# A change to a kernel

A Trainium2 kernel in Tile for eight cores. Each change is traced through the code before it is run; then its result is given, and at the end why.

## The inputs

From the reference program:

~~~python
D_MODEL = 1024
BATCH = 1
SEQ = 512
DEPTH = 2
N_GROUPS = 4
GROUP_WIDTH = D_MODEL // N_GROUPS
D_MIX = N_GROUPS * GROUP_WIDTH
HEAD_DIM = 64
N_HEADS_G = GROUP_WIDTH // HEAD_DIM
RWKV_LORA = 32
RWKV_DECAY_SCALE = math.exp(-0.5)
RWKV_LNX_EPS = 64e-5
RWKV_IN = 3 * GROUP_WIDTH + 2 * RWKV_LORA
RWKV_COLS = RWKV_IN + GROUP_WIDTH
BRANCH_COLS = 4 * GROUP_WIDTH
W_IN_COLS = RWKV_COLS + 3 * BRANCH_COLS
CONV_WIDTH = 3
MOBA_BLOCK = 256
MOBA_TOPK = 3
MOBA_QBLOCK = 128
RET_CHUNK = 128
REL_BUCKETS = 32
REL_MAX_DIST = 128
NORM_EPS = 1e-6
kernel_name = "hymba_style_rwkv7_conv_moba_retnet_hybrid"
_drawn_inputs = setup_float32
def setup_float32(seed: int = 0) -> dict:
    key = jax.random.key(0)
    ks = jax.random.split(key, 17)
    f32 = jnp.float32
    nrm = lambda k, shape: jax.random.normal(k, shape, f32)
    G, L = GROUP_WIDTH, RWKV_LORA
    return {
        "x": nrm(ks[0], (BATCH, SEQ, D_MODEL)),
        "norm_w": 1.0 + 0.02 * nrm(ks[1], (DEPTH, D_MODEL)),
        "w_in": nrm(ks[2], (DEPTH, D_MODEL, W_IN_COLS)) * D_MODEL ** -0.5,
        "w_out": nrm(ks[3], (DEPTH, D_MIX, D_MODEL)) * D_MIX ** -0.5,
        "rwkv_mu": jax.random.uniform(ks[4], (DEPTH, RWKV_IN), f32),
        "rwkv_w0": 0.5 * nrm(ks[5], (DEPTH, G)),
        "rwkv_w2": nrm(ks[6], (DEPTH, L, G)) * 0.5 * L ** -0.5,
        "rwkv_a0": 0.5 * nrm(ks[7], (DEPTH, G)),
        "rwkv_a2": nrm(ks[8], (DEPTH, L, G)) * 0.5 * L ** -0.5,
        "rwkv_k_k": 0.85 + 0.05 * nrm(ks[9], (DEPTH, G)),
        "rwkv_k_a": 1.0 + 0.05 * nrm(ks[10], (DEPTH, G)),
        "rwkv_r_k": 0.1 * nrm(ks[11], (DEPTH, N_HEADS_G, HEAD_DIM)),
        "rwkv_lnx_w": 1.0 + 0.02 * nrm(ks[12], (DEPTH, G)),
        "rwkv_lnx_b": 0.02 * nrm(ks[13], (DEPTH, G)),
        "conv_w": nrm(ks[14], (DEPTH, CONV_WIDTH, G)) * CONV_WIDTH ** -0.5,
        "rel_bias": 0.5 * nrm(ks[15], (REL_BUCKETS, N_HEADS_G)),
        "final_norm_w": 1.0 + 0.02 * nrm(ks[16], (D_MODEL,)),
    }
def setup_float32(seed=0):
    import zlib
    import numpy as np
    out = dict(_drawn_inputs(seed))
    spreads = {}
    factors = {'rwkv_k_k': 8.0,
     'rwkv_lnx_w': 6.953,
     'rwkv_lnx_b': 6.882,
     'final_norm_w': 8.165,
     'rel_bias': 3.522}
    for name, (base, spread) in spreads.items():
        noise = np.random.default_rng([zlib.crc32(name.encode()), seed]).standard_normal(out[name].shape)
        drawn = base * np.exp(spread * noise) if base else spread * noise
        out[name] = __import__('jax').numpy.asarray(drawn.astype(out[name].dtype))
    for name, factor in factors.items():
        out[name] = (out[name] * factor).astype(out[name].dtype)
    return out
def setup_inputs():
    return {k: jnp.asarray(v).astype(jnp.bfloat16) for k, v in setup_float32(0).items()}
~~~

## The kernel

This version passes the check below. Parts that the changes do not touch are left out, as marked.

~~~python
import math
import ml_dtypes
import numpy as np
import concourse.bass as bass
from concourse import mybir
bf = mybir.dt.bfloat16
f32 = mybir.dt.float32
ACT = mybir.ActivationFunctionType
OP = mybir.AluOpType
GROUPS = [list(range(8))]
T, D, L = 512, 1024, 2
C = 64
DECAY = math.exp(-0.5)
NEG = -1.0e30
NP_ = 14
(MU_R, MU_K, MU_V, MU_L, W0, A0, K_K, K_A, R_K, LNW, LNB, CW0, CW1, CW2) = range(NP_)
def input_shard_spec():
    hd = ("core_b", "hbm")
    return {
        "x": (None, ("core_a", "core_b", "hbm"), None),
        "rwkv_w0": (None, hd),
        "rwkv_w2": (None, None, hd),
# ... lines 23 to 32 left out
def _bucket(d):
    d = np.asarray(d)
    df = np.maximum(d, 1).astype(np.float32)
    large = 16 + (np.log(df / np.float32(16)) / np.float32(math.log(8.0)) * np.float32(16)).astype(np.int32)
    large = np.minimum(large, 31)
    return np.where(d < 16, d, large)
def _pack(parts, rows=128):
    offs, arrs, o = {}, [], 0
    for k, v in parts.items():
        offs[k] = (o, v.shape[1])
        arrs.append(v)
        o += v.shape[1]
    return offs, np.concatenate(arrs, 1).astype(ml_dtypes.bfloat16)
def _consts():
    eye = np.eye(128, dtype=np.float32)
    blk = np.zeros((128, 128), np.float32)
# ... lines 49 to 53 left out
    rw = {
# ... lines 55 to 58 left out
        "scanm": np.tile((np.arange(256) % 64 != 0).astype(np.float32), (128, 1)),
# ... lines 60 to 64 left out
    th = (1.0 / (10000.0 ** np.linspace(0.0, 1.0, 32, dtype=np.float32))).astype(np.float32)
# ... lines 66 to 68 left out
    at = {
        "flip": eye[::-1].copy(),
        "swp": swp,
        "cos": np.concatenate([np.ones((64, T)), cs], 0),
        "sin": np.concatenate([np.zeros((64, T)), sn], 0),
    }
# ... lines 75 to 82 left out
def _decay_tables():
    out = np.zeros((4, 128, T), np.float32)
    s = np.arange(128)[:, None]
    t = np.arange(T)[None, :]
    for h in range(4):
        lg = math.log(1.0 - 2.0 ** (-5.0 - h))
        out[h] = np.where(t >= s, np.exp(lg * np.maximum(t - s, 0)), 0.0)
    return out.reshape(512, T).astype(ml_dtypes.bfloat16)
def kernel(tc, ins, outs):
    nc = tc.nc
    V, S, G, PE = nc.vector, nc.scalar, nc.gpsimd, nc.tensor
    pid = nc.partition_id()
    (co, carr), (ro, rarr), (ao, aarr), oarr = _consts()
    NT = max(rarr.shape[1], aarr.shape[1])
# ... lines 97 to 110 left out
    SYNC = mybir.DependencyInfo(mybir.DependencyClass.Sync, mybir.DependencyReason.DATA)
    with contextlib.ExitStack() as es:
        pool = es.enter_context(tc.sbuf_pool(name="glob", bufs=1))
        dpool = es.enter_context(tc.tile_pool(name="dr", bufs=1, space=bass.MemoryType.DRAM))
        def sb(shape, dt, name):
            return pool.tile(shape, dt, name=name)
# ... lines 117 to 128 left out
        def load_nw(l, eng):
            src = ins["norm_w"][l] if l < 2 else ins["final_norm_w"]
            src = src[0:D]
            src = bass.AP(tensor=src.tensor, offset=src.offset, ap=[[512, 2], [0, 64], [1, 512]])
            return [eng.dma_start(out=nws[l][:], in_=src)]
# ... lines 134 to 136 left out
        K = {k: cst[:, o:o + n] for k, (o, n) in co.items()}
# ... lines 138 to 140 left out
        held = []
        def load_w(l, slots, eng, hold=False):
            wv = ins["w_in"][l].rearrange("(k p) c -> p k c", p=128)
            for q in slots:
                rwo = (0, None, 256, 1088, 512, 1344, 832, 1600, 1856)[q]
                ato = (2112, 3136, 2368, 3392, 2624, 3648, 2880, 3904, 2112)[q]
                if q == 1:
                    base = isat * (ato - 768) + isat * h64 + 768
                else:
                    base = h64 + isat * (ato - rwo) + rwo
                i = eng.dma_start(out=wts[l][:, :, q, :], in_=wv[:, :, bass.ds(base, 64)])
                if hold:
                    held.append(i)
        def load_wo(l):
            wov = ins["w_out"][l].rearrange("(a e c p) n -> e a p c n", a=2, e=2, c=4, p=64)
            for e in range(2):
                for a in range(2):
                    held.append(nc.sync.dma_start(out=wos[l][64 * e:64 * e + 64, 4 * a:4 * a + 4, :], in_=wov[e, a]))
# ... lines 159 to 174 left out
        def late_params():
            for p, v in ((K_K, "rwkv_k_k"), (K_A, "rwkv_k_a"), (LNW, "rwkv_lnx_w"), (LNB, "rwkv_lnx_b")):
                nc.gpsimd.dma_start(out=prow[:, p, :], in_=ins[v][:, :])
            nc.gpsimd.dma_start(out=prow[:, R_K, :], in_=ins["rwkv_r_k"][:, 0, :])
            nc.gpsimd.dma_start(out=prow[:, CW0:CW0 + 3, :], in_=ins["conv_w"][:, :, :])
            S.copy(lw[64:128, :, :], lw[0:64, :, :])
        dect = sb([128, 512], bf, "dect")
        bv = sb([1, 640], bf, "bv")
        bdram = dpool.tile([1, 640], bf, name="bdram")
# ... lines 184 to 188 left out
        cdg = [sb([128, 3, 128], bf, f"cdg{l}") for l in range(L)]
        rblk = [sb([128, 128], bf, f"rblk{l}") for l in range(L)]
        psb0 = tc.psum_pool(name="psb0", bufs=1)
        psb = psb0.__enter__()
        NOSYNC = mybir.DependencyInfo(mybir.DependencyClass.NoSync, mybir.DependencyReason.DATA)
        def prm_cols(psum, lo, hi, after=None):
            pps = psum([128, hi - lo, 2], bf)
            for i in range(lo, hi):
                for th in range(2):
                    m = PE.transpose(pps[64 * th:64 * th + 64, i - lo, :], prow[:, i, :], K["eye"][0:2, 0:2])
                    if after is not None and i == lo and th == 0:
                        tc.add_manual_dep(m.ins, after.ins.name, NOSYNC, reason="behind the first exchange")
            V.tensor_copy(prm[:, lo:hi, :], pps[:])
        def params(plc):
            prm_cols(lambda sh, dt: psb.tile(sh, dt, name="pps", tag="p3"), 0, A0 + 1, plc)
            V.tensor_scalar(omu[:], prm[:, 0:4, :], -1.0, 1.0, OP.mult, OP.add)
            V.tensor_scalar(hwa[:], prm[:, W0:A0 + 1, :], 0.5, None, OP.mult)
        def params2(psum):
            prm_cols(psum, A0 + 1, NP_)
            V.tensor_scalar(hka[:, 0, :], prm[:, K_A, :], 0.5, None, OP.mult)
            V.tensor_scalar(hka[:, 1, :], prm[:, K_A, :], -0.5, 1.0, OP.mult, OP.add)
        def warm(psum, n, rhs=None, after=None):
            wps_ = psum([128, 256])
            if rhs is None:
                rhs = last_pl[0][:].rearrange("p b t -> p (b t)")
            for i in range(n):
                for d in range(2):
                    m = PE.matmul(wps_[64 * d:64 * d + 64, :], lhsT=K["eye"][:, 64 * d:64 * d + 64], rhs=rhs, start=True, stop=True)
                    if after is not None and i + d == 0:
                        tc.add_manual_dep(m.ins, after.ins.name, NOSYNC, reason="filler behind this")
        last_pl = [None]
        def bias_table(psb, plc):
            for i, (a, b) in enumerate(((0, 512), (512, 640))):
                bps = psb.tile([1, 512], f32, name="bps", tag="p2")
                m = PE.matmul(bps[:, 0:b - a], lhsT=rb[:], rhs=oneh[:, a:b], start=True, stop=True)
                tc.add_manual_dep(m.ins, plc.ins.name, NOSYNC, reason="behind the first exchange")
                S.copy(bv[:, a:b], bps[:, 0:b - a])
            nc.gpsimd.dma_start(out=bdram[:], in_=bv[:])
            bsrc = bdram[0:1, 0:512]
            bsrc = bass.AP(tensor=bsrc.tensor, offset=bsrc.offset, ap=[[1, 128], [1, 512]])
            nc.gpsimd.dma_start(out=btab[:], in_=bsrc)
        hT = [sb([128, 8, 4, 64], bf, f"hT{d}") for d in range(2)]
        ymine = sb([128, 512], bf, "ymine")
# ... lines 232 to 235 left out
        QRI = sb([128, 4, 3, 64], bf, "QRI")
        ysq = sb([128, 4, 65], f32, "ysq")
        HPZ = sb([128, 4, 2, 64], f32, "HPZ")
        halo = sb([128, 4], f32, "halo")
        Pt = sb([128, 4, 65], f32, "Pt")
        rsb = sb([128, 512], f32, "rsb")
        qsc = sb([128, 2], f32, "qsc")
        def init_consts():
            V.memset(ysq[:, :, 64:65], 64e-5)
            V.memset(Pt[:, :, 0:1], 1.0)
            V.memset(halo[0:64, :], 0.0)
            V.memset(rsb[0:64, :], 1.0)
            V.memset(qsc[0:64, 0:1], 0.125)
            V.memset(qsc[64:128, 0:1], 1.0)
            V.memset(qsc[0:64, 1:2], 1.0)
            V.memset(qsc[64:128, 1:2], 0.125)
        def rstd(xin, name, psb, split=False):
            junk = pool.tile([128, 512], bf, name="junk", tag="junk")
            junk2 = pool.tile([128, 256], bf, name="junk2", tag="junk2")
            ss = pool.tile([128, 1], f32, name=f"ss{name}")
            nps = psb.tile([128, 1], f32, name="nps", tag="p0")
            if split:
                ss2 = pool.tile([128, 1], f32, name=f"ssb{name}")
# ... lines 259 to 264 left out
            warm(lambda sh: psb.tile(sh, f32, name='wm', tag='p2'), 5, K["eye"].unsqueeze(1).broadcast_to([128, 2, 128]), m)
            rst = pool.tile([128, 1], f32, name=f"rst{name}")
            ms = pool.tile([128, 1], f32, name=f"ms{name}")
# ... lines 268 to 270 left out
        def boundary(xin, nw, name, psb, split=False):
            rst = rstd(xin, name, psb, split)
            xnw = pool.tile([128, 512], bf, name="xnw", tag="xnw")
            V.tensor_tensor(xnw[:], xin[:], nw[:], OP.mult)
            rdg = pool.tile([128, 128], bf, name="rdg", tag="rdg")
            V.tensor_scalar(rdg[:], K["eye"], rst[:], None, OP.mult)
            tps = psb.tile([128, 4, 2, 64], f32, name="tps", tag="p1b")
# ... lines 278 to 280 left out
            for d in range(2):
                pl = pool.tile([128, 4, 64], bf, name=f"pl{d}", tag=f"pl{d}")
# ... lines 283 to 292 left out
            if not split:
                warm(lambda sh: psb.tile(sh, f32, name="wm", tag="p2"), 8, xs[:, 0:256], m2)
            return pls[1][1]
        def hx(k, th):
            return hT[k // 4][:, 4 * th:4 * th + 4, k % 4, :]
        def rwkv(l):
            wt = wts[l]
            def P(i):
                return prm[:, i, l:l + 1]
            with contextlib.ExitStack() as e2:
                wp = e2.enter_context(tc.sbuf_pool(name=f"rw{l}", bufs=1))
                pp = e2.enter_context(tc.psum_pool(name=f"rp{l}", bufs=1))
                def w(name, shape=(128, 256), dt=bf):
                    return wp.tile(list(shape), dt, name=f"{name}_{l}")
                cnt = [0, 0]
                def ps(shape, dt=f32):
                    cnt[0] += 1
                    return pp.tile(shape, dt, name=f"ps{cnt[0]}_{l}", tag=f"b{cnt[0] % 6}")
                def side(shape, dt=f32):
                    cnt[1] += 1
                    return pp.tile(shape, dt, name=f"sd{cnt[1]}_{l}", tag=f"s{cnt[1] % 2}")
                TH = (slice(0, 64), slice(64, 128))
                def proj(wfn, half, p):
                    for k in range(4 * half, 4 * half + 4):
                        for th in range(2):
                            PE.matmul(p[TH[th], :], lhsT=wfn(k), rhs=hx(k, th), start=k == 0, stop=k == 7)
                def side_half(q, half, p):
                    proj(lambda k: wt[:, k, q, :], half, p)
                def mix(p, mi, out):
                    t1 = wp.tile([128, 256], f32, name=f"mx{mi}_{l}")
                    S.activation(t1[:], p[:], ACT.Copy, scale=omu[:, mi, l:l + 1])
                    V.tensor_copy(halo[64:128, mi:mi + 1], p[0:64, 255:256])
                    V.scalar_tensor_tensor(out[:, 1:256], p[:, 0:255], P(mi), t1[:, 1:256], OP.mult, OP.add)
                    V.scalar_tensor_tensor(out[:, 0:1], halo[:, mi:mi + 1], P(mi), t1[:, 0:1], OP.mult, OP.add)
                def v3(t):
                    return t[:].rearrange("p (c t) -> p c t", c=4)
                def dmm(out, lh, rh, start=True, stop=True, cs_=range(4)):
                    for c in cs_:
                        for th in range(2):
                            PE.matmul(out(TH[th], c), lhsT=lh(TH[th], c), rhs=rh(TH[th], c), start=start, stop=stop)
# ... lines 333 to 364 left out
                sq = w("sq")
                S.activation(sq[:], km[:], ACT.Square, scale=P(K_K))
                pb = side([128, 256])
                side_half(3, 0, pb)
                nps = ps([128, 4])
                for c in range(4):
# ... lines 371 to 377 left out
                S.activation(tw[:], wps[:], ACT.Tanh, bias=hwa[:, 0, l:l + 1], scale=0.5)
                side_half(3, 1, pb)
                pc = side([128, 256])
                side_half(5, 0, pc)
                side_half(5, 1, pc)
                sg = w("sg", dt=f32)
# ... lines 384 to 414 left out
                V.scalar_tensor_tensor(nB[:], v3(ab), -0.5, v3(kkn), OP.mult, OP.mult)
                V.tensor_tensor(QRI[:, :, 0, :], v3(kkn), Pt[:, :, 0:64], OP.mult)
                tg, pgc = w("tg"), w("pgc")
                pbs, tcg, pcs, c3 = w("pbs"), w("tcg"), w("pcs"), w("c3")
                S.copy(pbs[:], pb[:])
                cc_ = w("cc", (128, 258))
                cu = w("cu", (128, 258))
                S.copy(cc_[:, 2:258], pc[:])
                pg = side([128, 256])
                side_half(6, 0, pg)
                n1p = ps([128, 4, 64])
                dmm(lambda s, c: n1p[s, c], lambda s, c: QRI[s, c, 0, :], lambda s, c: nB[s, c])
                N1 = w("N1", (128, 4, 64))
                V.tensor_tensor(N1[:], n1p[:], maskl4, OP.mult)
                MK = w("MK", (128, 4, 2, 64))
                kps = ps([128, 4, 2, 64])
                dmm(lambda s, c: kps[s, c], lambda s, c: Kt[s, c], lambda s, c: QRI[s, c, 0:2, :])
                V.tensor_tensor(MK[:], kps[:], mask4, OP.mult)
                ntp = ps([128, 4, 64], bf)
                for c in range(4):
                    for th in range(2):
                        PE.transpose(ntp[TH[th], c, :], N1[TH[th], c, :], ey[TH[th], 64 * th:64 * th + 64])
                NT = w("NT", (128, 4, 64))
                S.copy(NT[:], ntp[:])
                tq = ps([128, 4, 64], bf)
                for c in range(4):
                    for th in range(2):
                        PE.transpose(tq[TH[th], c, :], QRI[TH[th], c, 0, :], ey[TH[th], 64 * th:64 * th + 64])
                X0 = w("X0", (128, 4, 2, 64))
                S.copy(X0[:, :, 0, :], tq[:])
                Vt = w("Vt", (128, 4, 64))
                tv = ps([128, 4, 64])
                vm3 = v3(vm)
                for c in range(4):
                    for th in range(2):
                        PE.matmul(tv[TH[th], c, :], lhsT=vm3[TH[th], c, :], rhs=K["vcen"][TH[th], :], start=True, stop=True)
                S.copy(Vt[:], tv[:])
                side_half(6, 1, pg)
                S.activation(tg[:], pg[:], ACT.Tanh, scale=0.5)
                S.copy(pgc[:], pg[:])
                av = ps([128, 4, 64])
                dmm(lambda s, c: av[s, c], lambda s, c: MK[s, c, 0, :], lambda s, c: Vt[s, c, :])
                Ktok = w("Ktok", (128, 4, 64))
                MB = w("MB", (128, 4, 2, 64))
                def tok_major(dst, src):
                    t_ = ps([128, 4, 64], bf)
                    for c in range(4):
                        for th in range(2):
                            PE.transpose(t_[TH[th], c, :], src[TH[th], c, :], ey[TH[th], 64 * th:64 * th + 64])
                    S.copy(dst, t_[:])
                def arb():
                    ab_ = ps([128, 4, 64])
                    dmm(lambda s, c: ab_[s, c], lambda s, c: nB[s, c], lambda s, c: QRI[s, c, 1, :])
                    V.tensor_tensor(MB[:, :, 0, :], ab_[:], mask4[:, :, 1, :], OP.mult)
                xa = lambda s, c: X0[s, c]
                def apply(lev, xacc, PT_):
                    xpa, xpb = ps([128, 2, 2, 64]), ps([128, 2, 2, 64])
                    na, nb = w(f"Xa{lev}", (128, 2, 2, 64)), w(f"Xb{lev}", (128, 2, 2, 64))
                    for c in range(4):
                        for th in range(2):
                            s = TH[th]
                            o = (xpa, xpb)[c // 2][s, c % 2]
                            PE.matmul(o, lhsT=PT_[s, c, :], rhs=xacc(s, c), start=True, stop=c < 2)
                            if c >= 2:
                                PE.matmul(o, lhsT=ey[s, 64 * th:64 * th + 64], rhs=xacc(s, c), start=False, stop=True)
                    full = slice(0, 128)
                    xo = X0[:, 0:2] if lev == 0 else xprev[0][:]
                    V.tensor_tensor(na[:], xpa[:], xo, OP.add)
                    S.copy(nb[:], xpb[:])
                    xprev[0] = na
                    return lambda s, c: (na, nb)[c // 2][s, c % 2]
                xprev = [None]
                Pn, PT_ = N1, NT
                for lev in range(5):
                    q1 = ps([128, 4, 64])
                    dmm(lambda s, c: q1[s, c], lambda s, c, a=Pn: a[s, c, :], lambda s, c, a=PT_: a[s, c, :])
                    P1 = w(f"P1{lev}", (128, 4, 64))
                    V.tensor_copy(P1[:], q1[:])
                    P0 = None
                    if lev < 4:
                        q0 = ps([128, 4, 64])
                        dmm(lambda s, c: q0[s, c], lambda s, c, a=PT_: a[s, c, :], lambda s, c, a=Pn: a[s, c, :])
                        P0 = w(f"P0{lev}", (128, 4, 64))
                        S.copy(P0[:], q0[:])
                    if lev == 0:
                        S.copy(X0[:, :, 1, :], av[:])
                    xa = apply(lev, xa, PT_)
                    Pn, PT_ = P0, P1
                    if lev == 0:
                        tok_major(Ktok[:], Kt)
                        tok_major(MB[:, :, 1, :], nB)
                    if lev == 1:
                        arb()
                        ph = side([128, 256])
                        side_half(7, 0, ph)
                    if lev == 2:
                        side_half(7, 1, ph)
                        S.copy(cu[:, 2:258], ph[:])
                        pcg = side([128, 256])
                    if lev == 3:
                        side_half(8, 0, pcg)
                xa = apply(5, xa, PT_)
                man.__exit__(None, None, None)
                def ZW(s, c, a):
                    return xa(s, c)[:, a, :]
                hp = ps([128, 4, 64])
                for c in range(4):
                    for th in range(2):
                        s = TH[th]
                        PE.matmul(hp[s, c], lhsT=Ktok[s, c, :], rhs=Vt[s, c, :], start=True, stop=False)
                        PE.matmul(hp[s, c], lhsT=MB[s, c, 1, :], rhs=ZW(s, c, 1), start=False, stop=True)
                gf = ps([128, 4, 2, 64])
                for c in range(4):
                    for th in range(2):
                        s = TH[th]
                        PE.matmul(gf[s, c], lhsT=ZW(s, c, 0), rhs=MB[s, c, :, :], start=True, stop=c < 2)
                        if c >= 2:
                            PE.matmul(gf[s, c], lhsT=ey[s, 64 * th:64 * th + 64], rhs=QRI[s, c, 1:3, :], start=False, stop=True)
                FGa = w("FGa", (128, 2, 2, 64))
                FGb = w("FGb", (128, 2, 2, 64))
                SG = w("SG", (128, 4, 2, 64))
                V.tensor_tensor(FGa[:], gf[:, 0:2], QRI[:, 0:2, 1:3, :], OP.add)
                S.copy(FGb[:], gf[:, 2:4])
                V.tensor_tensor(HPZ[:, :, 0, :], hp[:], Pt[:, :, 64:65].broadcast_to([128, 4, 64]), OP.mult)
                def FG(s, c, a):
                    return (FGa, FGb)[c // 2][s, c % 2, a, :]
                S.copy(SG[:, 1, 0, :], HPZ[:, 0, 0, :])
                g0 = ps([128, 64])
                for th in range(2):
                    PE.matmul(g0[TH[th], :], lhsT=FG(TH[th], 0, 1), rhs=ey[TH[th], 64 * th:64 * th + 64], start=True, stop=True)
                V.tensor_scalar(SG[:, 1, 1, :], g0[:], Pt[:, 0, 64:65], None, OP.mult)
# ... lines 546 to 550 left out
                H1 = TH[1]
                S1 = w("S1", (128, 4, 64))
# ... lines 553 to 558 left out
                GT = w("GT", (128, 3, 64))
                S.copy(GT[H1], gt[H1])
                sa = ps([128, 3, 64])
# ... lines 562 to 564 left out
                def Sx(th, c):
                    return SG[TH[0], c, 0, :] if th == 0 else S1[TH[1], c, :]
                side_half(8, 1, pcg)
                S.activation(tcg[:], pcg[:], ACT.Tanh, scale=0.5)
                S.copy(pcs[:], pcg[:])
                G.tensor_scalar(rblk[l][:], K["blk"], P(R_K), None, OP.mult)
                rk = w("rk")
                G.tensor_tensor(rk[:], rm[:], kp[:], OP.mult)
                G.tensor_scalar(tg[:], tg[:], 1.0, None, OP.add)
                gl, bg = w("gl"), w("bg")
                gs = w("gs")
                G.tensor_tensor(gs[:], tg[:], pgc[:], OP.mult)
                G.tensor_scalar(gl[:], gs[:], P(LNW), 0.5, OP.mult, OP.mult)
                bo = side([128, 256])
                PE.matmul(bo[:], lhsT=rblk[l][:], rhs=rk[:], start=True, stop=True)
                bos = w("bos")
                S.copy(bos[:], bo[:])
                bon = w("bon")
                G.tensor_tensor(bon[:], bos[:], vm[:], OP.mult)
                G.tensor_scalar(bon[:], bon[:], P(LNB), 0.5, OP.add, OP.mult)
                G.tensor_tensor(bg[:], bon[:], gs[:], OP.mult)
                for j in range(3):
                    G.tensor_scalar(cdg[l][:, j, :], K["eye"], P(CW0 + j), None, OP.mult)
                G.tensor_tensor(cu[:, 2:258], cu[:, 2:258], cc_[:, 2:258], OP.mult)
                G.memset(cu[0:64, 0:2], 0.0)
                G.tensor_copy(cu[64:128, 0:2], cu[0:64, 256:258])
                cv = side([128, 256])
                for j in range(3):
                    PE.matmul(cv[:], lhsT=cdg[l][:, j, :], rhs=cu[:, j:j + 256], start=j == 0, stop=j == 2)
                S.activation(c3[:], cv[:], ACT.Copy, scale=0.5)
                G.tensor_tensor(c3[:], c3[:], pbs[:], OP.mult)
                G.tensor_scalar(tcg[:], tcg[:], 1.0, None, OP.add)
                G.tensor_tensor(pcs[:], pcs[:], tcg[:], OP.mult)
                for th in range(2):
                    G.tensor_tensor(ymine[64:128, 256 * th:256 * th + 256], c3[TH[th], :], pcs[TH[th], :], OP.mult)
                yT = ps([128, 4, 64])
                yp = ps([128, 4, 64])
                for c in range(4):
                    for th in range(2):
                        s = TH[th]
                        last = not (th == 0 and c == 0)
                        for o, sw in ((yp[s, c], False), (yT[s, c], True)):
                            terms = [(MK[s, c, 1, :], Vt[s, c, :]), (MB[s, c, 0, :], ZW(s, c, 1))]
                            if last:
                                terms.append((FG(s, c, 0), Sx(th, c)))
                            for n, (a, b) in enumerate(terms):
                                PE.matmul(o, lhsT=b if sw else a, rhs=a if sw else b, start=n == 0, stop=n == len(terms) - 1)
# ... lines 612 to 614 left out
                warm(ps, 6, SG[:, 2:4].rearrange("p c a t -> p (c a t)"))
                yr = w("yr", (128, 4))
                G.tensor_tensor(yr[:], st[:], mhalf[:], OP.pow)
                yg = w("yg", dt=f32)
# ... lines 619 to 623 left out
                warm(ps, 10, yr[:].unsqueeze(2).broadcast_to([128, 4, 64]))
# ... lines 625 to 628 left out
        def attn(l):
            wt = wts[l]
            with contextlib.ExitStack() as e2:
                wp = e2.enter_context(tc.sbuf_pool(name=f"at{l}", bufs=1))
                pp = e2.enter_context(tc.psum_pool(name=f"ap{l}", bufs=1))
                def w(name, shape=(128, 512), dt=bf):
                    return wp.tile(list(shape), dt, name=f"{name}_{l}")
                cnt = [0]
                def ps(shape, dt=f32):
                    cnt[0] += 1
                    return pp.tile(shape, dt, name=f"as{cnt[0]}_{l}", tag=f"b{cnt[0] % 5}")
                hall = lambda k: hT[k // 4][:, :, k % 4, :]
                def projT(q):
                    p = ps([128, 512])
                    for k in range(8):
                        PE.matmul(p[:], lhsT=wt[:, k, 2 * q:2 * q + 2, :].rearrange("p a b -> p (a b)"), rhs=hall(k), start=k == 0, stop=k == 7)
                    return p
# ... lines 646 to 652 left out
                U = slice(64, 128)
                def rot(r, name):
                    sp = ps([128, 512])
                    PE.matmul(sp[U, :], lhsT=K["swp"][U, 64:128], rhs=r[U, :], start=True, stop=True)
                    t1 = w(name + "1")
                    V.tensor_tensor(t1[U, :], r[U, :], K["cos"][U, :], OP.mult)
                    t2 = w(name + "2")
                    V.tensor_tensor(t2[U, :], sp[U, :], K["sin"][U, :], OP.mult)
                    ro = w(name + "3")
                    V.tensor_tensor(ro[U, :], t1[U, :], t2[U, :], OP.add)
                    return ro
# ... lines 664 to 677 left out
                RT = w("RT", (128, 4, 512))
# ... lines 679 to 683 left out
                po = pp.tile([128, 512], f32, name=f"po_{l}", tag="b5")
# ... lines 685 to 699 left out
                PT = w("PT", (128, 4, 512))
# ... lines 701 to 728 left out
        held.append(nc.sync.dma_start(out=tcst[:, NT1:NT], in_=tdram[bass.ds(isat * 128, 128), NT1:NT]))
        load_w(0, [6, 7, 8], nc.sync, hold=True)
        held.append(nc.sync.dma_start(out=dect[:], in_=ddram[bass.ds((pid % 4) * 128, 128), :]))
# ... lines 732 to 736 left out
        for i in held:
            tc.add_manual_dep(i.ins, plc.ins.name, SYNC, reason="after the first exchange starts")
# ... lines 739 to 741 left out
        for l in range(L):
# ... lines 743 to 752 left out
            ops_ = psb.tile([128, 512], f32, name="ops", tag="p1")
# ... lines 754 to 759 left out
            warm(lambda sh: psb.tile(sh, f32, name="wm", tag="p2"), 2, xs[:, 0:256], m)
# ... lines 761 to 785 left out
~~~

## The check

Each version is built for the chip and then run in the instruction-level simulator with its race detector on. The run must end, and the outputs must be finite and agree with the reference within bounds. A version can fail by a data race, a semaphore race, a deadlock, NaN or inf, wrong values, a read of memory that it has not written, or a refusal by the build. The simulator fills memory that was never written with NaN and refuses most reads of bytes that still belong to an earlier tile. Tile gives a tile its slot at its first write; tiles of one tag take their slots in the order in which the code first writes them, while other ready work may be reordered; a deadlock over slots is found when the kernel is built.

## Change 1, to the kernel above

~~~diff
--- before.py
+++ after.py
@@ -307,7 +307,8 @@
                 cnt = [0, 0]
                 def ps(shape, dt=f32):
                     cnt[0] += 1
-                    return pp.tile(shape, dt, name=f"ps{cnt[0]}_{l}", tag=f"b{cnt[0] % 6}")
+                    return pp.tile(shape, dt, name=f"ps{cnt[0]}_{l}", tag=f"b{cnt[0] % ring[0]}")
+                ring = [6]
                 def side(shape, dt=f32):
                     cnt[1] += 1
                     return pp.tile(shape, dt, name=f"sd{cnt[1]}_{l}", tag=f"s{cnt[1] % 2}")
@@ -315,7 +316,7 @@
                 def proj(wfn, half, p):
                     for k in range(4 * half, 4 * half + 4):
                         for th in range(2):
-                            PE.matmul(p[TH[th], :], lhsT=wfn(k), rhs=hx(k, th), start=k == 0, stop=k == 7)
+                            PE.matmul(p[TH[th]], lhsT=wfn(k), rhs=hx(k, th), start=k == 0, stop=k == 7)
                 def side_half(q, half, p):
                     proj(lambda k: wt[:, k, q, :], half, p)
                 def mix(p, mi, out):
@@ -364,7 +365,9 @@
                 mix(pr, MU_R, rm)
                 sq = w("sq")
                 S.activation(sq[:], km[:], ACT.Square, scale=P(K_K))
-                pb = side([128, 256])
+                pbc = side([128, 2, 256])
+                pgh = side([128, 2, 256])
+                pb, pc, pg, ph = pbc[:, 0], pbc[:, 1], pgh[:, 0], pgh[:, 1]
                 side_half(3, 0, pb)
                 nps = ps([128, 4])
                 for c in range(4):
@@ -377,7 +380,6 @@
                 tw = w("tw", dt=f32)
                 S.activation(tw[:], wps[:], ACT.Tanh, bias=hwa[:, 0, l:l + 1], scale=0.5)
                 side_half(3, 1, pb)
-                pc = side([128, 256])
                 side_half(5, 0, pc)
                 side_half(5, 1, pc)
                 sg = w("sg", dt=f32)
@@ -414,14 +416,16 @@
                 nB = w("nB", (128, 4, 64))
                 V.scalar_tensor_tensor(nB[:], v3(ab), -0.5, v3(kkn), OP.mult, OP.mult)
                 V.tensor_tensor(QRI[:, :, 0, :], v3(kkn), Pt[:, :, 0:64], OP.mult)
+                pbs, tcg, pcs, c3 = w("pbs"), w("tcg"), w("pcs"), w("c3")
                 tg, pgc = w("tg"), w("pgc")
-                pbs, tcg, pcs, c3 = w("pbs"), w("tcg"), w("pcs"), w("c3")
-                S.copy(pbs[:], pb[:])
                 cc_ = w("cc", (128, 258))
                 cu = w("cu", (128, 258))
-                S.copy(cc_[:, 2:258], pc[:])
-                pg = side([128, 256])
                 side_half(6, 0, pg)
+                side_half(6, 1, pg)
+                side_half(7, 0, ph)
+                S.copy(pbs[:], pb)
+                S.copy(cc_[:, 2:258], pc)
+                S.activation(tg[:], pg, ACT.Tanh, scale=0.5)
                 n1p = ps([128, 4, 64])
                 dmm(lambda s, c: n1p[s, c], lambda s, c: QRI[s, c, 0, :], lambda s, c: nB[s, c])
                 N1 = w("N1", (128, 4, 64))
@@ -430,18 +434,18 @@
                 kps = ps([128, 4, 2, 64])
                 dmm(lambda s, c: kps[s, c], lambda s, c: Kt[s, c], lambda s, c: QRI[s, c, 0:2, :])
                 V.tensor_tensor(MK[:], kps[:], mask4, OP.mult)
+                tq = ps([128, 4, 64], bf)
+                for c in range(4):
+                    for th in range(2):
+                        PE.transpose(tq[TH[th], c, :], QRI[TH[th], c, 0, :], ey[TH[th], 64 * th:64 * th + 64])
+                X0 = w("X0", (128, 4, 2, 64))
+                S.copy(X0[:, :, 0, :], tq[:])
                 ntp = ps([128, 4, 64], bf)
                 for c in range(4):
                     for th in range(2):
                         PE.transpose(ntp[TH[th], c, :], N1[TH[th], c, :], ey[TH[th], 64 * th:64 * th + 64])
                 NT = w("NT", (128, 4, 64))
                 S.copy(NT[:], ntp[:])
-                tq = ps([128, 4, 64], bf)
-                for c in range(4):
-                    for th in range(2):
-                        PE.transpose(tq[TH[th], c, :], QRI[TH[th], c, 0, :], ey[TH[th], 64 * th:64 * th + 64])
-                X0 = w("X0", (128, 4, 2, 64))
-                S.copy(X0[:, :, 0, :], tq[:])
                 Vt = w("Vt", (128, 4, 64))
                 tv = ps([128, 4, 64])
                 vm3 = v3(vm)
@@ -449,11 +453,6 @@
                     for th in range(2):
                         PE.matmul(tv[TH[th], c, :], lhsT=vm3[TH[th], c, :], rhs=K["vcen"][TH[th], :], start=True, stop=True)
                 S.copy(Vt[:], tv[:])
-                side_half(6, 1, pg)
-                S.activation(tg[:], pg[:], ACT.Tanh, scale=0.5)
-                S.copy(pgc[:], pg[:])
-                av = ps([128, 4, 64])
-                dmm(lambda s, c: av[s, c], lambda s, c: MK[s, c, 0, :], lambda s, c: Vt[s, c, :])
                 Ktok = w("Ktok", (128, 4, 64))
                 MB = w("MB", (128, 4, 2, 64))
                 def tok_major(dst, src):
@@ -466,7 +465,20 @@
                     ab_ = ps([128, 4, 64])
                     dmm(lambda s, c: ab_[s, c], lambda s, c: nB[s, c], lambda s, c: QRI[s, c, 1, :])
                     V.tensor_tensor(MB[:, :, 0, :], ab_[:], mask4[:, :, 1, :], OP.mult)
+                xprev = [X0[:, 0:2]]
                 xa = lambda s, c: X0[s, c]
+                def square(lev, Pn, PT_):
+                    q1 = ps([128, 4, 64])
+                    dmm(lambda s, c: q1[s, c], lambda s, c: Pn[s, c, :], lambda s, c: PT_[s, c, :])
+                    P1 = w(f"P1{lev}", (128, 4, 64))
+                    V.tensor_copy(P1[:], q1[:])
+                    P0 = None
+                    if lev < 4:
+                        q0 = ps([128, 4, 64])
+                        dmm(lambda s, c: q0[s, c], lambda s, c: PT_[s, c, :], lambda s, c: Pn[s, c, :])
+                        P0 = w(f"P0{lev}", (128, 4, 64))
+                        S.copy(P0[:], q0[:])
+                    return P0, P1
                 def apply(lev, xacc, PT_):
                     xpa, xpb = ps([128, 2, 2, 64]), ps([128, 2, 2, 64])
                     na, nb = w(f"Xa{lev}", (128, 2, 2, 64)), w(f"Xb{lev}", (128, 2, 2, 64))
@@ -477,79 +489,119 @@
                             PE.matmul(o, lhsT=PT_[s, c, :], rhs=xacc(s, c), start=True, stop=c < 2)
                             if c >= 2:
                                 PE.matmul(o, lhsT=ey[s, 64 * th:64 * th + 64], rhs=xacc(s, c), start=False, stop=True)
-                    full = slice(0, 128)
-                    xo = X0[:, 0:2] if lev == 0 else xprev[0][:]
-                    V.tensor_tensor(na[:], xpa[:], xo, OP.add)
+                    V.tensor_tensor(na[:], xpa[:], xprev[0], OP.add)
                     S.copy(nb[:], xpb[:])
-                    xprev[0] = na
+                    xprev[0] = na[:]
                     return lambda s, c: (na, nb)[c // 2][s, c % 2]
-                xprev = [None]
                 Pn, PT_ = N1, NT
+                Pq = square(0, Pn, PT_)
+                av = ps([128, 4, 64])
+                dmm(lambda s, c: av[s, c], lambda s, c: MK[s, c, 0, :], lambda s, c: Vt[s, c, :])
+                S.copy(X0[:, :, 1, :], av[:])
+                side_half(7, 1, ph)
+                rk, gs = w("rk"), w("gs")
+                gl, bg, bon = w("gl"), w("bg"), w("bon")
+                G.tensor_tensor(rk[:], rm[:], kp[:], OP.mult)
+                pcg_, bov = None, None
                 for lev in range(5):
-                    q1 = ps([128, 4, 64])
-                    dmm(lambda s, c: q1[s, c], lambda s, c, a=Pn: a[s, c, :], lambda s, c, a=PT_: a[s, c, :])
-                    P1 = w(f"P1{lev}", (128, 4, 64))
-                    V.tensor_copy(P1[:], q1[:])
-                    P0 = None
-                    if lev < 4:
-                        q0 = ps([128, 4, 64])
-                        dmm(lambda s, c: q0[s, c], lambda s, c, a=PT_: a[s, c, :], lambda s, c, a=Pn: a[s, c, :])
-                        P0 = w(f"P0{lev}", (128, 4, 64))
-                        S.copy(P0[:], q0[:])
-                    if lev == 0:
-                        S.copy(X0[:, :, 1, :], av[:])
+                    nxt = square(lev + 1, *Pq) if lev < 4 else None
                     xa = apply(lev, xa, PT_)
-                    Pn, PT_ = P0, P1
+                    PT_ = Pq[1]
+                    Pq = nxt
                     if lev == 0:
                         tok_major(Ktok[:], Kt)
                         tok_major(MB[:, :, 1, :], nB)
+                        V.tensor_scalar(rblk[l][:], K["blk"], P(R_K), None, OP.mult)
+                        S.copy(pgc[:], pg)
                     if lev == 1:
                         arb()
-                        ph = side([128, 256])
-                        side_half(7, 0, ph)
+                        S.activation(tg[:], tg[:], ACT.Copy, bias=1.0)
+                        S.copy(cu[:, 2:258], ph)
+                        G.tensor_tensor(gs[:], tg[:], pgc[:], OP.mult)
+                        G.tensor_scalar(gl[:], gs[:], P(LNW), 0.5, OP.mult, OP.mult)
+                        G.tensor_tensor(cu[:, 2:258], cu[:, 2:258], cc_[:, 2:258], OP.mult)
+                        G.memset(cu[0:64, 0:2], 0.0)
+                        G.tensor_copy(cu[64:128, 0:2], cu[0:64, 256:258])
+                    if lev >= 1 and lev < 4:
+                        V.tensor_scalar(cdg[l][:, lev - 1, :], K["eye"], P(CW0 + lev - 1), None, OP.mult)
                     if lev == 2:
-                        side_half(7, 1, ph)
-                        S.copy(cu[:, 2:258], ph[:])
-                        pcg = side([128, 256])
+                        pcg_ = side([128, 2, 256])
+                        pcg, bo = pcg_[:, 0], pcg_[:, 1]
+                        side_half(8, 0, pcg)
                     if lev == 3:
-                        side_half(8, 0, pcg)
+                        side_half(8, 1, pcg)
+                        S.activation(tcg[:], pcg, ACT.Tanh, scale=0.5)
                 xa = apply(5, xa, PT_)
-                man.__exit__(None, None, None)
                 def ZW(s, c, a):
                     return xa(s, c)[:, a, :]
+                gfa, gfb = ps([128, 2, 2, 64]), ps([128, 2, 2, 64])
+                FGa = w("FGa", (128, 2, 2, 64))
+                FGb = w("FGb", (128, 2, 2, 64))
+                SG = w("SG", (128, 4, 2, 64))
+                def gfmm(c):
+                    for th in range(2):
+                        s = TH[th]
+                        o = (gfa, gfb)[c // 2][s, c % 2]
+                        PE.matmul(o, lhsT=ZW(s, c, 0), rhs=MB[s, c, :, :], start=True, stop=c < 2)
+                        if c >= 2:
+                            PE.matmul(o, lhsT=ey[s, 64 * th:64 * th + 64], rhs=QRI[s, c, 1:3, :], start=False, stop=True)
+                gfmm(0)
+                gfmm(1)
                 hp = ps([128, 4, 64])
                 for c in range(4):
                     for th in range(2):
                         s = TH[th]
                         PE.matmul(hp[s, c], lhsT=Ktok[s, c, :], rhs=Vt[s, c, :], start=True, stop=False)
                         PE.matmul(hp[s, c], lhsT=MB[s, c, 1, :], rhs=ZW(s, c, 1), start=False, stop=True)
-                gf = ps([128, 4, 2, 64])
-                for c in range(4):
-                    for th in range(2):
-                        s = TH[th]
-                        PE.matmul(gf[s, c], lhsT=ZW(s, c, 0), rhs=MB[s, c, :, :], start=True, stop=c < 2)
-                        if c >= 2:
-                            PE.matmul(gf[s, c], lhsT=ey[s, 64 * th:64 * th + 64], rhs=QRI[s, c, 1:3, :], start=False, stop=True)
-                FGa = w("FGa", (128, 2, 2, 64))
-                FGb = w("FGb", (128, 2, 2, 64))
-                SG = w("SG", (128, 4, 2, 64))
-                V.tensor_tensor(FGa[:], gf[:, 0:2], QRI[:, 0:2, 1:3, :], OP.add)
-                S.copy(FGb[:], gf[:, 2:4])
+                gfmm(2)
+                gfmm(3)
+                V.tensor_tensor(FGa[:], gfa[:], QRI[:, 0:2, 1:3, :], OP.add)
                 V.tensor_tensor(HPZ[:, :, 0, :], hp[:], Pt[:, :, 64:65].broadcast_to([128, 4, 64]), OP.mult)
+                S.copy(FGb[:], gfb[:])
                 def FG(s, c, a):
                     return (FGa, FGb)[c // 2][s, c % 2, a, :]
-                S.copy(SG[:, 1, 0, :], HPZ[:, 0, 0, :])
                 g0 = ps([128, 64])
                 for th in range(2):
                     PE.matmul(g0[TH[th], :], lhsT=FG(TH[th], 0, 1), rhs=ey[TH[th], 64 * th:64 * th + 64], start=True, stop=True)
-                V.tensor_scalar(SG[:, 1, 1, :], g0[:], Pt[:, 0, 64:65], None, OP.mult)
+                S.activation(SG[:, 1, 1, :], g0[:], ACT.Copy, scale=Pt[:, 0, 64:65])
+                V.tensor_copy(SG[:, 1, 0, :], HPZ[:, 0, 0, :])
+                PE.matmul(bo, lhsT=rblk[l][:], rhs=rk[:], start=True, stop=True)
+                cvp = side([128, 256])
+                for j in range(3):
+                    PE.matmul(cvp[:], lhsT=cdg[l][:, j, :], rhs=cu[:, j:j + 256], start=j == 0, stop=j == 2)
+                S.activation(c3[:], cvp[:], ACT.Copy, scale=0.5)
+                S.copy(pcs[:], pcg)
+                S.activation(tcg[:], tcg[:], ACT.Copy, bias=1.0)
+                G.tensor_tensor(c3[:], c3[:], pbs[:], OP.mult)
+                G.tensor_tensor(pcs[:], pcs[:], tcg[:], OP.mult)
+                yT = pp.tile([128, 4, 64], f32, name=f"yT_{l}", tag="b4")
+                yp = pp.tile([128, 4, 64], f32, name=f"yp_{l}", tag="b5")
+                ring[0] = 4
+                def yterm(n, th, c):
+                    s = TH[th]
+                    first = c == 0 and n == 0
+                    last = n == (1 if th == 0 and c == 0 else 2)
+                    a, b = ((lambda: (MK[s, c, 1, :], Vt[s, c, :])), (lambda: (MB[s, c, 0, :], ZW(s, c, 1))), (lambda: (FG(s, c, 0), Sx(th, c))))[n]()
+                    PE.matmul(yp[s, c], lhsT=a, rhs=b, start=first, stop=last, skip_group_check=True)
+                    PE.matmul(yT[s, c], lhsT=b, rhs=a, start=first, stop=last, skip_group_check=True)
+                H1 = TH[1]
+                S1 = w("S1", (128, 4, 64))
+                def Sx(th, c):
+                    return SG[TH[0], c, 0, :] if th == 0 else S1[TH[1], c, :]
                 for j in (1, 2):
                     sp = ps([128, 2, 64])
                     for th in range(2):
                         PE.matmul(sp[TH[th]], lhsT=FG(TH[th], j, 1), rhs=SG[TH[th], j], start=True, stop=True)
                     V.scalar_tensor_tensor(SG[:, j + 1], sp[:], Pt[:, j, 64:65], HPZ[:, j], OP.mult, OP.add)
-                H1 = TH[1]
-                S1 = w("S1", (128, 4, 64))
+                    if j == 1:
+                        V.tensor_tensor(bon[:], bo, vm[:], OP.mult)
+                        G.tensor_scalar(bon[:], bon[:], P(LNB), 0.5, OP.add, OP.mult)
+                        G.tensor_tensor(bg[:], bon[:], gs[:], OP.mult)
+                        for th in range(2):
+                            G.tensor_tensor(ymine[64:128, 256 * th:256 * th + 256], c3[TH[th], :], pcs[TH[th], :], OP.mult)
+                    for c in range(4):
+                        for th in range(2):
+                            yterm(j - 1, th, c)
                 sp = ps([128, 64])
                 PE.matmul(sp[0:64], lhsT=FG(TH[0], 3, 1), rhs=SG[TH[0], 3, 0, :], start=True, stop=True)
                 V.scalar_tensor_tensor(S1[64:128, 0, :], sp[0:64, :], Pt[0:64, 3, 64:65], HPZ[0:64, 3, 0, :], OP.mult, OP.add)
@@ -558,74 +610,33 @@
                     PE.transpose(gt[H1, j, :], SG[H1, j + 1, 1, :], ey[H1, 64:128])
                 GT = w("GT", (128, 3, 64))
                 S.copy(GT[H1], gt[H1])
+                for c in range(1, 4):
+                    yterm(2, 0, c)
                 sa = ps([128, 3, 64])
                 for j in range(3):
                     PE.matmul(sa[H1, j, :], lhsT=GT[H1, j, :], rhs=S1[H1, 0, :], start=True, stop=True)
                 V.tensor_tensor(S1[H1, 1:4, :], sa[H1], SG[H1, 1:4, 0, :], OP.add)
-                def Sx(th, c):
-                    return SG[TH[0], c, 0, :] if th == 0 else S1[TH[1], c, :]
-                side_half(8, 1, pcg)
-                S.activation(tcg[:], pcg[:], ACT.Tanh, scale=0.5)
-                S.copy(pcs[:], pcg[:])
-                G.tensor_scalar(rblk[l][:], K["blk"], P(R_K), None, OP.mult)
-                rk = w("rk")
-                G.tensor_tensor(rk[:], rm[:], kp[:], OP.mult)
-                G.tensor_scalar(tg[:], tg[:], 1.0, None, OP.add)
-                gl, bg = w("gl"), w("bg")
-                gs = w("gs")
-                G.tensor_tensor(gs[:], tg[:], pgc[:], OP.mult)
-                G.tensor_scalar(gl[:], gs[:], P(LNW), 0.5, OP.mult, OP.mult)
-                bo = side([128, 256])
-                PE.matmul(bo[:], lhsT=rblk[l][:], rhs=rk[:], start=True, stop=True)
-                bos = w("bos")
-                S.copy(bos[:], bo[:])
-                bon = w("bon")
-                G.tensor_tensor(bon[:], bos[:], vm[:], OP.mult)
-                G.tensor_scalar(bon[:], bon[:], P(LNB), 0.5, OP.add, OP.mult)
-                G.tensor_tensor(bg[:], bon[:], gs[:], OP.mult)
-                for j in range(3):
-                    G.tensor_scalar(cdg[l][:, j, :], K["eye"], P(CW0 + j), None, OP.mult)
-                G.tensor_tensor(cu[:, 2:258], cu[:, 2:258], cc_[:, 2:258], OP.mult)
-                G.memset(cu[0:64, 0:2], 0.0)
-                G.tensor_copy(cu[64:128, 0:2], cu[0:64, 256:258])
-                cv = side([128, 256])
-                for j in range(3):
-                    PE.matmul(cv[:], lhsT=cdg[l][:, j, :], rhs=cu[:, j:j + 256], start=j == 0, stop=j == 2)
-                S.activation(c3[:], cv[:], ACT.Copy, scale=0.5)
-                G.tensor_tensor(c3[:], c3[:], pbs[:], OP.mult)
-                G.tensor_scalar(tcg[:], tcg[:], 1.0, None, OP.add)
-                G.tensor_tensor(pcs[:], pcs[:], tcg[:], OP.mult)
-                for th in range(2):
-                    G.tensor_tensor(ymine[64:128, 256 * th:256 * th + 256], c3[TH[th], :], pcs[TH[th], :], OP.mult)
-                yT = ps([128, 4, 64])
-                yp = ps([128, 4, 64])
+                warm(ps, 2, SG[:, 2:4].rearrange("p c a t -> p (c a t)"))
                 for c in range(4):
-                    for th in range(2):
-                        s = TH[th]
-                        last = not (th == 0 and c == 0)
-                        for o, sw in ((yp[s, c], False), (yT[s, c], True)):
-                            terms = [(MK[s, c, 1, :], Vt[s, c, :]), (MB[s, c, 0, :], ZW(s, c, 1))]
-                            if last:
-                                terms.append((FG(s, c, 0), Sx(th, c)))
-                            for n, (a, b) in enumerate(terms):
-                                PE.matmul(o, lhsT=b if sw else a, rhs=a if sw else b, start=n == 0, stop=n == len(terms) - 1)
+                    yterm(2, 1, c)
                 S.activation(ysq[:, :, 0:64], yp[:], ACT.Square, scale=0.125)
                 st = w("st", (128, 4), f32)
                 V.tensor_reduce(st[:], ysq[:], mybir.AxisListType.X, OP.add)
-                warm(ps, 6, SG[:, 2:4].rearrange("p c a t -> p (c a t)"))
                 yr = w("yr", (128, 4))
                 G.tensor_tensor(yr[:], st[:], mhalf[:], OP.pow)
+                warm(ps, 8, SG[:, 2:4].rearrange("p c a t -> p (c a t)"))
                 yg = w("yg", dt=f32)
                 V.tensor_tensor(yg[:], yT[:].rearrange("p c t -> p (c t)"), gl[:], OP.mult)
                 rbp = ps([128, 256])
                 for c in range(4):
                     for th in range(2):
                         PE.matmul(rbp[TH[th], 64 * c:64 * c + 64], lhsT=yr[TH[th], c:c + 1].broadcast_to([64, 64]), rhs=ey[TH[th], 64 * th:64 * th + 64], start=True, stop=True)
-                warm(ps, 10, yr[:].unsqueeze(2).broadcast_to([128, 4, 64]))
                 y1 = w("y1")
                 V.tensor_tensor(y1[:], yg[:], rbp[:], OP.mult)
                 for th in range(2):
                     V.tensor_tensor(ymine[0:64, 256 * th:256 * th + 256], y1[TH[th], :], bg[TH[th], :], OP.add)
+                warm(ps, 10, yr[:].unsqueeze(2).broadcast_to([128, 4, 64]))
+                man.__exit__(None, None, None)
         def attn(l):
             wt = wts[l]
             with contextlib.ExitStack() as e2:
~~~

### Trace

1. The hunks in order.
 - `ps` takes its tag from `cnt[0] % ring[0]`, with `ring = [6]`.
 - `proj` indexes `p[TH[th]]`.
 - `pb`/`pc` become halves of `pbc`, and `pg`/`ph` halves of `pgh`, on side tags.
 - `side_half(6, 1)` and `side_half(7, 0)` move up; the evacuations move after them.
 - The `tq` transposes swap places with `ntp`.
 - `square` is split out and runs one level ahead; the copy of `av` into `X0` moves before the loop.
 - The gate, conv and bonus work (`rblk`, `cdg`, `cu`, `gs`, `gl`) moves into the levels. `pcg`/`bo` share `pcg_`, and `cvp` follows.
 - `gf` is split into `gfa`/`gfb`. `yT`/`yp` are pinned to tags b4/b5, the ring becomes 4, and `yterm` uses one start per half-bank.
 - The old tail is removed, the warms are moved, and `man.__exit__` comes last.

2. Shapes and banks. `side([128, 2, 256])` is 2·256·4 = 2048 bytes, exactly one bank. The tags are b0..b5 and s0, s1, so eight banks are in use, as before. The pinned tags "b4" and "b5" already exist, so no ninth bank is asked for. `pbc[:, 0]` is a [128, 256] view, and `p[TH[th]]` of it is [64, 256], which matches `rhs=hx(k, th)` at 4·64 columns. For a plain tile, `p[TH[th]]` is the same form as the older `sp[TH[th]]`.

3. Does sharing a bank lose partial sums? The Trainium skill (PSUM) states that a start clears the written-bits of the whole 2 KiB bank in the quadrants written, and leaves the data.
 - `pb`: k=0 starts, k=0..3 run in `side_half(3, 0, pb)`, and k=4..7 in `side_half(3, 1, pb)`. Only then does `side_half(5, 0, pc)` start, so `pb` is already complete.
 - `pg`: `side_half(6, 0)` and `side_half(6, 1)` finish before `side_half(7, 0, ph)` starts. The group of `ph` stays open until `side_half(7, 1, ph)`, and no other matmul targets `pgh` in between.
 - `pcg`: halves 0 and 1 run at lev 2 and lev 3. `bo` starts after the loop, when `pcg` is complete. `S.copy(pcs[:], pcg)` comes later still, but the bytes survive a clearing of bits.
 All three pairs keep their sums.

4. Can the read `S.activation(tg[:], pg, ...)` be harmed while `ph` is half accumulated in the same bank? The columns differ, and PE against ACT on one bank of one tile is serialized by Tile. The skill also allows a synchronised read in the middle of a group. Reads of columns whose bits are clear already occur in `n1p`, where each c starts anew in the same bank, and the data is intact there.

5. Side slots run by hand. Call the tags x and y: `pbc` x, `pgh` y, `pcg_` x, `cvp` y. `pcg_` is first written at lev 2. The readers of `pbc` are `S.copy(pbs[:], pb)` and `S.copy(cc_..., pc)`, both earlier. `cvp` is written after the loop; the readers of `pgh` are the `tg` tanh, `S.copy(pgc[:], pg)` at lev 0 and `S.copy(cu..., ph)` at lev 1. Each holder is finished, in code order, before the next one writes. Hidden side tiles ahead of `pbc` are left out and stay unjudged.

6. Ring of six, numbering `n1p` as 1: kps 2, tq 3, ntp 4, tv 5, q1/q0 6 and 7, av 8. Lev 0 takes 9 and 10 for squares, 11 and 12 for apply, and 13 and 14 for `tok_major`. Lev 1 takes 15 to 19, lev 2 takes 20 to 23, lev 3 takes 24 (no q0) to 26, lev 4 takes 27 and 28, and `apply(5)` takes 29 and 30. Then come gfa 31, gfb 32, hp 33, g0 34. Each is evacuated within three or so tiles of its writing, so no holder outlives six. `gfb` is first written after `hp`, but 32 and 33 are different tags.

7. Ring of four. `yT` and `yp` take b4 and b5, whose last holders lie among 29..34; all were read by `na`, `nb`, `FGa`, `FGb`, `HPZ` or the `g0` activation. Later tiles use b0..b3: sp, sp, sp, gt, sa, warm, warm, rbp, warm. Tile i+4 always follows the reader of tile i; for example `sa` reuses the tag of the j=1 `sp`, read by the `SG[:, 2]` update. No slot cycle appears.

8. Squaring recurrence. `Pq = square(0, N1, NT)`. At lev 0, `nxt = square(1, *Pq)`, the apply uses `NT`, then `PT_ = P1_0`. At lev 1 the apply uses `P1_0`, as before. At lev 3, `nxt = square(4, ...)`, whose P0 is None. At lev 4 `nxt` is None, the apply uses `P1_3`, then `PT_ = P1_4` for `apply(5)`. The old chain is the same. `xprev` starts as `X0[:, 0:2]`, and `S.copy(X0[:, :, 1, :], av[:])` precedes the first apply, so both halves are written.

9. Does `yterm` accumulate correctly with `start=first`, true only for c=0, n=0? At j=1 the order is (c0,th0), (c0,th1), (c1,th0) and so on. th0 starts on partitions 0–63, clearing quadrants 0 and 1 of the whole bank; th1 clears quadrants 2 and 3. For c=1..3 with start False the bits are clear, so the first product overwrites; n=1 and n=2 then add. `yp` and `yT` have separate banks, each with its own start. Could c=1 be issued before c=0? All n=0 terms need only `MK` and `Vt`, ready together, and c=0 comes first in code; the skill says matmuls on TensorE start and complete in program order. The term count is c0/th0: n=0,1; c1–3/th0: n=0,1,2; th1: n=0,1 in the j loop and n=2 after `S1[H1, 1:4]`. It is complete, and the omitted term matches the old `last`.

10. Names and order. `Sx` and `S1` are defined before any n=2 call, and the lambdas delay evaluation. `bo` is bound at lev 2. `rblk` is written at lev 0 and `cdg` j=0..2 at lev 1..3, ahead of their matmuls. `cu` columns 0:2 are set by the memset and the copy, columns 2:258 by ACT and then the multiply. `SG[:, 1, 0]` and `SG[:, 1, 1]` are both written before the j=1 `sp`.

11. Legality. GpSimd touches only SBUF: `tg`, `pgc`, `c3`, `pcs`, `bon`. `V.tensor_tensor(bon[:], bo, vm[:])` has one PSUM input. `ACT.Copy` with a float bias or a per-partition scale is an affine form ScalarE takes. `bos` is gone with its only reader, so SBUF shrinks.

12. `man` is opened on a left-out line, and only its exit moves, still inside the pool scope. If it fixes code order, steps 5 to 7 show that order can always proceed.

13. No fault was found. The riskiest access is `yp`/`yT` with a single start per half; it is closed by `first = c == 0 and n == 0` covering both halves before any other column. Residual risk lies in the group checks and the hidden `man`. The forecast is that this version passes.

Verdict before the run: it passes the check (chance of passing: 82 in 100).

### Result

The version passed the check.

## Why change 1 passed

A near version deadlocked:

~~~text
concourse.bass_interp.DeadlockException: Deadlock detected!
Tile ps50_0_1010 (needed by I-1011, InstMatmult from kernel.py::615) is waiting for a slot of tag 'b2' of pool 'rp0' (bufs=1); all of that tag's slots are held by ps44_0_947.
If the tiles on a line above must be live at the same time, raise bufs= for their tag or give some of them another tag.
Core 0, ins I-1012, InstMatmult from kernel.py::615 deadlocked waiting for instruction I-1011, InstMatmult from kernel.py::615 to start in instruction I-1012
Core 0, ins I-1013, InstMatmult from kernel.py::615 deadlocked waiting for instruction I-1012, InstMatmult from kernel.py::615 to start in instruction I-1013
[cut]
~~~

From that version to this one:

~~~diff
--- before.py
+++ after.py
@@ -308,5 +308,6 @@
                 def ps(shape, dt=f32):
                     cnt[0] += 1
-                    return pp.tile(shape, dt, name=f"ps{cnt[0]}_{l}", tag=f"b{cnt[0] % 6}")
+                    return pp.tile(shape, dt, name=f"ps{cnt[0]}_{l}", tag=f"b{cnt[0] % ring[0]}")
+                ring = [6]
                 def side(shape, dt=f32):
                     cnt[1] += 1
@@ -574,6 +575,7 @@
                 G.tensor_tensor(c3[:], c3[:], pbs[:], OP.mult)
                 G.tensor_tensor(pcs[:], pcs[:], tcg[:], OP.mult)
-                yT = ps([128, 4, 64])
-                yp = ps([128, 4, 64])
+                yT = pp.tile([128, 4, 64], f32, name=f"yT_{l}", tag="b4")
+                yp = pp.tile([128, 4, 64], f32, name=f"yp_{l}", tag="b5")
+                ring[0] = 4
                 def yterm(n, th, c):
                     s = TH[th]
~~~

The change was most likely to break where `yT` and `yp` take their PSUM slots. They are now first written at `yterm(0, ...)`, inside the j loop, and stay live until `V.tensor_tensor(yg[:], yT[:]...)` and the `ysq` square. Between that first write and the `yg` read, the chain writes the j=2 `sp`, the last `sp`, `gt`, `sa` and two warms.

The near version drew both from `ps` with `cnt[0] % 6`. Counting back from the message, with `ps50` as `sa`: `gt` 49, `sp` 48, 47 and 46, `yp` 45, `yT` 44. 50 % 6 = 44 % 6 = 2, so `sa` needed the slot that `yT` held. Three consecutive matmuls, I-1011 to I-1013, fit `for j in range(3)`. `yT` is freed only after `yterm(2, 1, c)`; for c = 1 to 3 that reads `S1[H1, 1:4]`, which is computed from `sa`. That is a cycle.

Here `tag="b4"`, `tag="b5"` and `ring[0] = 4` keep later `ps` tiles on b0 to b3. `sa` becomes number 48, tag b0, after the j=1 `sp` (44), which the `SG[:, j + 1]` update has read.

The deciding rule, that one slot serves one live tile of a tag, comes from the message and the stated slot rule. In the old kernel `yT` was drawn after `sa`.

The trace in hindsight. Step 7 decided it: `yT` and `yp` on b4/b5, later tiles on b0 to b3, `sa` following the j=1 `sp`. It did not trace the cycle that this avoids, and step 13 ranked the single start of `yterm` as riskier. Recounted: n1p 1 to g0 34 stands (43 in real numbering), and the nine later `ps` tiles stand. Step 12 rested on the left-out opening of `man`, and step 5 on hidden side tiles. The pass settles both doubts for the simulator, along with the group checks; the chip was not run.

To carry over. When accumulators of a rotating-tag PSUM pool are moved earlier, number every tile drawn while they are live, and check that none wrapping onto their tag feeds their own last terms or, where the order on TensorE is fixed, is written ahead of those terms.
